# A change to a kernel

A Trainium2 kernel in Tile for eight cores. Each change is traced through the code before it is run; then its result is given, and at the end why.

## The inputs

From the reference program:

~~~python
D_MODEL = 1024
BATCH = 1
SEQ = 512
DEPTH = 2
N_A_LAYERS = DEPTH // 2
N_B_LAYERS = DEPTH - N_A_LAYERS
HEAD_DIM = 64
N_FOX_HEADS = 12
FOX_WIDTH = N_FOX_HEADS * HEAD_DIM
N_DIFF_HEADS = 6
DIFF_QK_WIDTH = N_DIFF_HEADS * 2 * HEAD_DIM
DIFF_V_WIDTH = N_DIFF_HEADS * 2 * HEAD_DIM
N_MEM = 256
N_MEM_HEADS = 4
MEM_WIDTH = N_MEM_HEADS * HEAD_DIM
MIX_WIDTH = FOX_WIDTH + MEM_WIDTH
A_IN_WIDTH = 3 * FOX_WIDTH + N_FOX_HEADS + MEM_WIDTH
B_IN_WIDTH = DIFF_QK_WIDTH + MEM_WIDTH
SHARED_KV_WIDTH = DIFF_QK_WIDTH + DIFF_V_WIDTH
D_FF = -(-8 * D_MODEL // (3 * 256)) * 256
BLOCK_Q = 128
ROPE_THETA = 10000.0
NORM_EPS = 1e-6
kernel_name = "yoco_fox_diffattn_hybrid"
_drawn_inputs = setup_float32
def setup_float32(seed: int = 0) -> dict:
    key = jax.random.key(0)
    ks = jax.random.split(key, 20)
    def nrm(k, shape, fan_in):
        return jax.random.normal(k, shape, jnp.float32) * (fan_in ** -0.5)
    def gain(k, shape):
        return 1.0 + 0.02 * jax.random.normal(k, shape, jnp.float32)
    return {
        "x": jax.random.normal(ks[0], (BATCH, SEQ, D_MODEL), jnp.float32),
        "mem": jax.random.normal(ks[1], (BATCH, N_MEM, D_MODEL), jnp.float32),
        "attn_norm_g": gain(ks[2], (DEPTH, D_MODEL)),
        "mem_norm_g": gain(ks[3], (DEPTH, D_MODEL)),
        "w_mem_kv": nrm(ks[4], (DEPTH, D_MODEL, 2 * MEM_WIDTH), D_MODEL),
        "w_out": nrm(ks[5], (DEPTH, MIX_WIDTH, D_MODEL), MIX_WIDTH),
        "ffn_norm_g": gain(ks[6], (DEPTH, D_MODEL)),
        "w_gate_up": nrm(ks[7], (DEPTH, D_MODEL, 2 * D_FF), D_MODEL),
        "w_down": nrm(ks[8], (DEPTH, D_FF, D_MODEL), D_FF),
        "a_w_in": nrm(ks[9], (N_A_LAYERS, D_MODEL, A_IN_WIDTH), D_MODEL),
        "a_b_f": jax.random.uniform(ks[10], (N_A_LAYERS, N_FOX_HEADS), jnp.float32, 1.0, 4.0),
        "b_w_in": nrm(ks[11], (N_B_LAYERS, D_MODEL, B_IN_WIDTH), D_MODEL),
        "b_lambda_q1": 0.1 * jax.random.normal(ks[12], (N_B_LAYERS, HEAD_DIM), jnp.float32),
        "b_lambda_k1": 0.1 * jax.random.normal(ks[13], (N_B_LAYERS, HEAD_DIM), jnp.float32),
        "b_lambda_q2": 0.1 * jax.random.normal(ks[14], (N_B_LAYERS, HEAD_DIM), jnp.float32),
        "b_lambda_k2": 0.1 * jax.random.normal(ks[15], (N_B_LAYERS, HEAD_DIM), jnp.float32),
        "b_subln_g": gain(ks[16], (N_B_LAYERS, 2 * HEAD_DIM)),
        "kv_norm_g": gain(ks[17], (D_MODEL,)),
        "w_kv_shared": nrm(ks[18], (D_MODEL, SHARED_KV_WIDTH), D_MODEL),
        "final_norm_g": gain(ks[19], (D_MODEL,)),
    }
def setup_float32(seed=0):
    import zlib
    import numpy as np
    out = dict(_drawn_inputs(seed))
    spreads = {}
    factors = {'attn_norm_g': 3.397,
     'mem_norm_g': 8.0,
     'b_lambda_q2': 200.0,
     'b_subln_g': 100.36,
     'kv_norm_g': 4.323,
     'final_norm_g': 22.816,
     'ffn_norm_g': 3.648,
     'b_lambda_q1': 2.736}
    for name, (base, spread) in spreads.items():
        noise = np.random.default_rng([zlib.crc32(name.encode()), seed]).standard_normal(out[name].shape)
        drawn = base * np.exp(spread * noise) if base else spread * noise
        out[name] = jnp.asarray(drawn.astype(out[name].dtype))
    for name, factor in factors.items():
        out[name] = (out[name] * factor).astype(out[name].dtype)
    return out
def setup_inputs():
    return {k: jnp.asarray(v).astype(jnp.bfloat16) for k, v in setup_float32(0).items()}
~~~

## The kernel

This version passes the check below.

~~~python
import math
import numpy as np
import ml_dtypes
from concourse import mybir
import concourse.bass as bass
BF = mybir.dt.bfloat16
HF = mybir.dt.float16
F32 = mybir.dt.float32
ALU = mybir.AluOpType
ACT = mybir.ActivationFunctionType
AX = mybir.AxisListType
ds = bass.ds
EPS = 1e-6
G8 = [list(range(8))]
LAMBDA_INIT = 0.8 - 0.6 * math.exp(-0.3)
NEG = -1e30
def input_shard_spec():
    return {"x": (None, ("core_a", "core_b", "hbm"), None)}
def _consts():
    bf = ml_dtypes.bfloat16
    ident = np.eye(128, dtype=np.float32)
    perm = np.zeros((128, 128), np.float32)
    for i in range(128):
        perm[i ^ 32, i] = 1.0
    q = np.arange(128)
    tri = np.where(q[:, None] >= q[None, :], 0.0, NEG).astype(np.float32)
    uo = np.where(q[:, None] <= q[None, :], 1.0, 0.0).astype(np.float32)
    cb = np.concatenate([ident, perm, tri, uo], axis=1).astype(bf)
    msk = np.zeros((2, 128, 256), np.float32)
    for e in range(2):
        rows = 64 * (q // 32) + 32 * e + (q % 32)
        msk[e] = np.where(rows[:, None] >= np.arange(256)[None, :], 0.0, NEG)
    sel = np.zeros((8, 76, 256), np.float32)
    for c in range(8):
        p, e = c // 2, c % 2
        for o in (0, 64):
            sel[c, o + 3 * p + 2 * e, :128] = 1.0
            sel[c, o + 3 * p + 1, 128:] = 1.0
    inv = np.power(10000.0, -np.arange(32, dtype=np.float64) * (2.0 / 64))
    ang = np.arange(512, dtype=np.float64)[None, :] * inv[np.arange(128) % 32][:, None]
    sgn = np.where((np.arange(128) % 64) < 32, -1.0, 1.0)[:, None]
    rope = np.concatenate([np.cos(ang), np.sin(ang) * -sgn], axis=1).astype(np.float32)
    return cb, msk.astype(bf), sel.astype(bf), rope
def kernel(tc, ins, outs):
    nc = tc.nc
    V, S, T, P = nc.vector, nc.scalar, nc.tensor, nc.gpsimd
    out = outs[0]
    cb_d, msk_d, sel_d, rope_d = [
        nc.inline_tensor(a, name=n) for a, n in zip(_consts(), ("cst_cb", "cst_msk", "cst_sel", "cst_rope"))
    ]
    pid = nc.partition_id()
    e_ = pid % 2
    p_ = pid // 2
    own = p_ * 3 + e_ * 2
    sh = p_ * 3 + 1
    ET = mybir.EngineType
    from contextlib import ExitStack
    with ExitStack() as st:
        cp = st.enter_context(tc.sbuf_pool(name="cp", bufs=1))
        wk = st.enter_context(tc.sbuf_pool(name="wk", bufs=2))
        pp = st.enter_context(tc.psum_pool(name="pp", bufs=8))
        st.enter_context(tc.manual_schedule(engines={ET.PE, ET.SP, ET.Activation, ET.DVE, ET.Pool}))
        def ps(shape=(128, 512), dt=F32):
            return pp.tile(list(shape), dt, name="ps", tag="ps")
        def sb(shape, dt, name, **kw):
            return cp.tile(list(shape), dt, name=name, **kw)
        def load(dst, src, eng=None):
            return (eng or nc.sync).dma_start(out=dst, in_=src)
        def wcols(dst, w, off, n):
            return load(dst, w[:, ds(off, n)].rearrange("(k p) c -> p k c", p=128))
        def gate(dma, inst):
            tc.add_manual_dep(dma.ins, inst.ins.name, mybir.DependencyInfo(mybir.DependencyClass.Sync, mybir.DependencyReason.DATA),
                              reason="loads leave the DMA queues to the exchanges")
        x = ins["x"][0]
        wa = ins["a_w_in"][0]
        xo = sb([64, 1024], BF, "xo")
        load(xo[:], x[:, :])
        cb = sb([128, 512], BF, "cb")
        load(cb[:, 0:128], cb_d[:, 0:128])
        gr0 = sb([8, 128], BF, "gr0")
        load(gr0[:], ins["attn_norm_g"][0].rearrange("(a b) -> a b", b=128))
        S.preload_act_table_set("natural_log_exp_and_others")
        bfb = sb([128, 12], BF, "bfb")
        load(bfb[:], ins["a_b_f"][0:1, :].to_broadcast([128, 12]), nc.scalar)
        ident, perm, tri, upper = cb[:, 0:128], cb[:, 128:256], cb[:, 256:384], cb[:, 384:512]
        WV = sb([128, 8, 140], BF, "WVa")
        WK = sb([128, 8, 128], BF, "WKa")
        WQ = sb([128, 8, 128], BF, "WQa")
        load(WV[:, :, 128:140], wa[:, 2304:2316].rearrange("(k p) c -> p k c", p=128))
        mn = sb([128, 2, 1024], BF, "mn")
        load(mn[:], ins["mem"][0].rearrange("(t p) c -> p t c", p=128))
        wcols(WK[:, :, 0:64], wa, own * 64 + 768, 64)
        wcols(WK[:, :, 64:128], wa, sh * 64 + 768, 64)
        epst = sb([128, 1], F32, "epst")
        V.memset(epst[:], EPS)
        wz = sb([128, 512], BF, "wz")
        V.memset(wz[:], 0.0)
        ones = sb([128, 128], BF, "ones")
        V.memset(ones[:], 1.0 / 1024)
        one512 = sb([128, 384], BF, "one512")
        P.memset(one512[:], 1.0)
        ones32 = sb([128, 64], F32, "ones32")
        P.memset(ones32[:], 1.0)
        one1 = sb([1, 1], F32, "one1")
        P.memset(one1[:], 1.0)
        crow = sb([76, 512], HF, "crow")
        P.memset(crow[:], 0.0)
        id16 = sb([128, 128], HF, "id16")
        P.tensor_copy(id16[:], ident)
        def warm(n, cols=512):
            o = ps()
            for _ in range(n):
                T.matmul(o[:, 0:cols], wz[:, 0:128], wz[:, 0:cols], start=True, stop=True)
        def rstd_of(dst, ms):
            S.activation(dst, ms, ACT.Ln, bias=epst[0:dst.shape[0], :])
            return S.activation(dst, dst, ACT.Exp, scale=-0.5)
        AL = "R p S f -> S p R f"
        XT = [sb([128, 4, 2, 8, 64], HF, "XT0", tag="X0")]
        hT = sb([128, 2, 4, 8, 64], HF, "hT", tag="X1")
        RB = [sb([128, 8, 64], F32, f"RB{i}") for i in range(4)]
        RSt = [sb([128, 4, 8, 2, 64], HF, "RS0", tag="RS")]
        warm(3)
        ssx = sb([64, 2], F32, "ssx")
        jk = [wk.tile([64, 512], BF, name=f"jk{i}", tag="b512", bufs=6) for i in range(2)]
        S.activation(jk[0][:], xo[:, 0:512], ACT.Square, scale=1.0 / 32, accum_out=ssx[:, 0:1])
        V.scalar_tensor_tensor(jk[1][:], xo[:, 512:1024], 1.0 / 1024, xo[:, 512:1024], ALU.mult, ALU.mult, accum_out=ssx[:, 1:2])
        g0p = ps((128, 8), BF)
        T.transpose(g0p[:], gr0[:], ident[0:8, 0:8])
        warm(4)
        g0 = sb([128, 8], F32, "g0")
        rx = sb([64, 1], F32, "rx")
        V.tensor_tensor(rx[:], ssx[:, 0:1], ssx[:, 1:2], ALU.add)
        rstd_of(rx[:], rx[:])
        V.tensor_copy(g0[:], g0p[:])
        xh = sb([64, 1024], HF, "xh")
        V.tensor_scalar(xh[:], xo[:], rx[:], None, ALU.mult)
        pt = ps((128, 8, 64), HF)
        for k in range(8):
            T.transpose(pt[:, k, :], xh[:, k * 128:(k + 1) * 128], id16[0:64, 0:64])
        hs = sb([128, 2, 4, 64], HF, "hs")
        with tc.collective(replica_groups=G8, shared_outs=[hT[:]], sems=2) as cc:
            for h in range(2):
                hsi = V.tensor_tensor(hs[:, h], pt[:, 4 * h:4 * h + 4, :], g0[:, 4 * h:4 * h + 4].unsqueeze(2).to_broadcast([128, 4, 64]), ALU.mult)
                i0 = cc.remote_dma_broadcast_einops(hT[:, h], hs[:, h], remote_sem=cc.sems[h], repeat="R p k f -> S p k R f")
                cc.wait_inc(cc.sems[h], i0, acquire=[hT[:, h]])
        gate(wcols(WQ[:, :, 0:64], wa, own * 64, 64), hsi)
        wcols(WQ[:, :, 64:128], wa, sh * 64, 64)
        load(cb[:, 128:512], cb_d[:, 128:512])
        gr = sb([64, 128], BF, "gr")
        GI = dict(a0=0, a1=8, m0=16, m1=24, f0=32, f1=40, kv=48, fin=56)
        for i, n in enumerate(("attn_norm_g", "mem_norm_g", "ffn_norm_g")):
            load(gr[16 * i:16 * i + 16, :], ins[n][:, :].rearrange("l (a b) -> (l a) b", b=128))
        for i, n in enumerate(("kv_norm_g", "final_norm_g")):
            load(gr[48 + 8 * i:56 + 8 * i, :], ins[n][:].rearrange("(a b) -> a b", b=128))
        sel = sb([76, 256], BF, "sel")
        load(sel[:], sel_d[ds(pid, 1), :, :].rearrange("a p c -> p (a c)"))
        msk = sb([128, 256], BF, "msk")
        load(msk[:], msk_d[ds(e_, 1), :, :].rearrange("a p c -> p (a c)"))
        wcols(WV[:, :, 0:64], wa, own * 64 + 1536, 64)
        wcols(WV[:, :, 64:128], wa, sh * 64 + 1536, 64)
        WMK = [sb([128, 8, 128], BF, f"wmk{l}") for l in range(2)]
        WM = sb([128, 8, 64], BF, "WMa")
        def load_wmk(l):
            wcols(WMK[l][:, :, 0:64], ins["w_mem_kv"][l], p_ * 64, 64)
            wcols(WMK[l][:, :, 64:128], ins["w_mem_kv"][l], p_ * 64 + 256, 64)
        load_wmk(0)
        wcols(WM[:], wa, p_ * 64 + 2316, 64)
        load_wmk(1)
        WOa = sb([128, 8, 1024], BF, "WOa", tag="WO")
        wo = ins["w_out"][0]
        wo12 = wo[0:768, :].rearrange("(p m d) c -> m d p c", m=3, d=64)
        for h in range(2):
            load(WOa[0:64, 4 * h:4 * h + 4:2, :], wo12[0, :, 2 * h:2 * h + 2, :])
            load(WOa[0:64, 4 * h + 1:4 * h + 4:2, :], wo12[2, :, 2 * h:2 * h + 2, :])
            load(WOa[64:128, 2 * h:2 * h + 2, :], wo12[1, :, 2 * h:2 * h + 2, :])
            load(WOa[64:128, 4 + 2 * h:6 + 2 * h, :], wo[768 + 128 * h:896 + 128 * h, :].rearrange("(t p) c -> p t c", p=64))
        MJ = (128, 128, 96)
        GU = [sb([128, 8, 704], BF, f"GU{l}") for l in range(2)]
        WD = [sb([128, 3, 1024], BF, f"WD{l}") for l in range(2)]
        def load_gu(l, ks=(0, 4)):
            w = ins["w_gate_up"][l]
            return [load(GU[l][:, k:k + 4, 352 * h:352 * h + 352],
                         w[128 * k:128 * k + 512, ds(pid * 352 + 2816 * h, 352)].rearrange("(k p) c -> p k c", p=128))
                    for k in ks for h in range(2)]
        def load_wd(l):
            w = ins["w_down"][l]
            load(WD[l][:, 0:2, :], w[ds(pid * 352, 256), :].rearrange("(j p) c -> p j c", p=128))
            load(WD[l][0:96, 2, :], w[ds(pid * 352 + 256, 96), :])
        load_gu(0)
        wb, wkv = ins["b_w_in"][0], ins["w_kv_shared"]
        WKb = sb([128, 8, 128], BF, "WKb")
        WQb = sb([128, 8, 128], BF, "WQb")
        WMb = sb([128, 8, 64], BF, "WMb")
        WVb = sb([128, 8, 256], BF, "WVb")
        CR = sb([128, 512], F32, "CR")
        SR = sb([128, 512], F32, "SR")
        def load_b():
            first = wcols(WVb[:, :, 0:128], wkv, (own // 2) * 128 + 768, 128)
            wcols(WVb[:, :, 128:256], wkv, (sh // 2) * 128 + 768, 128)
            wcols(WKb[:, :, 0:64], wkv, own * 64, 64)
            wcols(WKb[:, :, 64:128], wkv, sh * 64, 64)
            wcols(WQb[:, :, 0:64], wb, own * 64, 64)
            wcols(WQb[:, :, 64:128], wb, sh * 64, 64)
            wcols(WMb[:], wb, p_ * 64 + 768, 64)
            return first
        sg = sb([128, 1], BF, "sg")
        lam4 = sb([128, 4, 64], BF, "lam4")
        def load_small():
            load(CR[:], rope_d[:, 0:512])
            load(SR[:], rope_d[:, 512:1024])
            load(sg[:], ins["b_subln_g"][0].rearrange("(a b) -> a b", b=1))
            for i, n in enumerate(("b_lambda_q1", "b_lambda_k1", "b_lambda_q2", "b_lambda_k2")):
                load(lam4[:, i, :], ins[n][0:1, :].to_broadcast([128, 64]))
        WOb = None
        def load_wob():
            wo1 = ins["w_out"][1]
            first = None
            for h in range(6):
                d = load(WOb[:, h, :], wo1[128 * h:128 * h + 128, :])
                first = first or d
            for h in range(2):
                load(WOb[64 * h:64 * h + 64, 6:8, :], wo1[768 + 128 * h:896 + 128 * h, :].rearrange("(t p) c -> p t c", p=64))
            return first
        def bcast_rows(rs, n):
            o = ps((n, 128 * len(rs)))
            for t, r in enumerate(rs):
                d = wk.tile([128, 128], F32, name="d32", bufs=2)
                V.tensor_scalar(d[:], ident, r[:], None, ALU.mult)
                T.matmul(o[:, 128 * t:128 * t + 128], ones32[:, 0:n], d[:], start=True, stop=True)
            return o
        MT = sb([128, 8, 256], BF, "MT")
        rm = []
        def tr8(src, idn, dt):
            pt = ps((128, 8, 128), dt)
            for k in range(8):
                T.transpose(pt[:, k, :], src[:, k * 128:(k + 1) * 128], idn)
            return pt
        def pre_mem_t(t):
            pt = tr8(mn[:, t, :], ident, BF)
            d = MT[:, :, 128 * t:128 * t + 128]
            junk = wk.tile([128, 1024], BF, name="junk", bufs=2)
            ss = wk.tile([128, 1], F32, name="ss", bufs=2)
            r_ = sb([128, 1], F32, f"rm{t}")
            if t:
                S.copy(d, pt[:])
                V.scalar_tensor_tensor(junk[:], mn[:, t, :], 1.0 / 1024, mn[:, t, :], ALU.mult, ALU.mult, accum_out=ss[:])
            else:
                V.tensor_copy(d, pt[:])
                S.activation(junk[:], mn[:, t, :], ACT.Square, scale=1.0 / 32, accum_out=ss[:])
            rstd_of(r_[:], ss[:])
            rm.append(r_)
        warm(1)
        pre_mem_t(0)
        pre_mem_t(1)
        warm(4)
        def hk(k):
            return hT[:, k // 4, k % 4]
        kps, fps = ps((128, 8, 64)), ps((128, 4, 12))
        for h in range(2):
            for t in range(4):
                for k in range(4 * h, 4 * h + 4):
                    T.matmul(fps[:, t, :], hk(k)[:, 2 * t:2 * t + 2, :], WV[:, k, 128:140],
                             start=(k == 0 and t == 0), stop=(k == 7), skip_group_check=True)
            for k in range(4 * h, 4 * h + 4):
                T.matmul(kps[:], WK[:, k, :], hk(k), start=(k == 0), stop=(k == 7))
        zf = sb([128, 4, 12], F32, "zf")
        V.tensor_tensor(zf[:], fps[:], bfb[:].unsqueeze(1).to_broadcast([128, 4, 12]), ALU.add)
        az = sb([128, 48], F32, "az")
        zff = zf[:].rearrange("p a b -> p (a b)")
        S.activation(az[:], zff, ACT.Abs)
        S.activation(az[:], az[:], ACT.Exp, scale=-1.0)
        S.activation(az[:], az[:], ACT.Ln, bias=1.0)
        zm = sb([128, 48], F32, "zm")
        V.tensor_scalar(zm[:], zff, -1.0, 0.0, ALU.mult, ALU.max)
        KTa = sb([128, 512], HF, "KTa")
        S.copy(KTa[:], kps[:].rearrange("p a b -> p (a b)"))
        nlf = sb([128, 48], F32, "nlf")
        V.tensor_tensor(nlf[:], zm[:], az[:], ALU.add)
        nlh = sb([128, 4, 12], HF, "nlh")
        nhf = nlh[:].rearrange("p a b -> p (a b)")
        V.tensor_copy(nhf, nlf[:])
        nll = sb([128, 4, 12], HF, "nll")
        V.tensor_tensor(nll[:].rearrange("p a b -> p (a b)"), nlf[:], nhf, ALU.subtract)
        ncs = ps((12, 512))
        for b in range(4):
            for i, w in enumerate((nlh, nll)):
                T.matmul(ncs[:, 128 * b:128 * b + 128], w[:, b, :], upper, start=(b == 0 and i == 0), stop=(b == 3 and i == 1), skip_group_check=True)
                if b < 3:
                    T.matmul(ncs[:, 128 * b + 128:512], w[:, b, :], one512[:, 0:384 - 128 * b], start=False, stop=False, skip_group_check=True)
        def proj(w, n, rhs_of, N=512, shape=None):
            o = ps((n, N) if shape is None else shape)
            for k in range(8):
                T.matmul(o[:], w[:, k, 0:n], rhs_of(k), start=(k == 0), stop=(k == 7))
            return o
        qps = proj(WQ, 128, hk, shape=(128, 8, 64))
        S.copy(crow[0:12, :], ncs[:])
        V.tensor_tensor(crow[64:76, :], ncs[:], crow[0:12, :], ALU.subtract)
        QOa = sb([64, 512], HF, "QOa")
        V.tensor_scalar(QOa[:], qps[0:64].rearrange("p a b -> p (a b)"), 0.125, None, ALU.mult)
        QSa = sb([128, 8, 32], HF, "QSa")
        V.tensor_scalar(QSa[64:128], qps[64:128, :, ds(e_ * 32, 32)], 0.125, None, ALU.mult)
        Va = sb([128, 4, 128], HF, "Va")
        def v_tile(t):
            v = ps((128, 128))
            for k in range(8):
                T.matmul(v[:], hk(k)[:, 2 * t:2 * t + 2, :], WV[:, k, 0:128], start=(k == 0), stop=(k == 7))
            (S.copy if t % 2 else V.tensor_copy)(Va[:, t, :], v[:])
        def sub32(ap):
            return ap.rearrange("p (b s) -> p b s", s=64)[:, :, ds(e_ * 32, 32)]
        class Tile_:
            pass
        def mk_tile(q, kT, nk, biases, vof, dv, part0, evac):
            a = Tile_()
            a.q, a.kT, a.nk, a.biases, a.vof, a.dv, a.p0, a.evac = q, kT, nk, biases, vof, dv, part0, evac
            return a
        def st_scores(a):
            nk = a.nk
            a.s = s = ps()
            T.matmul(s[:, 0:nk], a.q, a.kT, start=True, stop=not a.biases)
            for i, (l, r, c0) in enumerate(a.biases):
                T.matmul(s[:, c0:nk], l, r, start=False, stop=(i == len(a.biases) - 1))
        def st_max(a):
            nk, s = a.nk, a.s
            a.nm = wk.tile([128, 1], F32, name="nm", bufs=6)
            V.tensor_reduce(a.nm[:], s[:, 0:nk], AX.X, ALU.max, negate=True)
            a.pr = wk.tile([128, 512], HF, name="pr", bufs=4)
            a.rs = wk.tile([128, 1], F32, name="rsum", bufs=6)
            S.activation(a.pr[:, 0:nk], s[:, 0:nk], ACT.Exp, bias=a.nm[:], accum_out=a.rs[:])
        def st_diag(a):
            V.reciprocal(a.rs[:], a.rs[:])
            a.dg = wk.tile([128, 128], HF, name="dg", bufs=4)
            V.tensor_scalar(a.dg[:], id16[:], a.rs[:], None, ALU.mult)
        def st_transpose(a, i):
            nk = a.nk
            pt = ps()
            for b in range(nk // 128):
                T.matmul(pt[:, 128 * b:128 * b + 128], a.pr[:, 128 * b:128 * b + 128], a.dg[:], start=True, stop=True)
            a.pT = wk.tile([128, 512], HF, name="pT", bufs=3)
            S.copy(a.pT[:, 0:nk], pt[:, 0:nk])
        def st_av(a, i):
            nb = a.nk // 128
            y = ps((128, 128))
            yv = y[a.p0:a.p0 + a.dv, :]
            for b in range(nb):
                T.matmul(yv, a.vof(b), a.pT[:, 128 * b:128 * b + 128], start=(b == 0), stop=(b == nb - 1))
            a.done = a.evac(yv, S if i % 2 else V)
        def attention(tiles, depth=1):
            n = len(tiles)
            def scores(i):
                if i < n:
                    st_scores(tiles[i])
            for i in range(depth):
                scores(i)
            for i in range(n + 4):
                if i < n:
                    if tiles[i].pre:
                        tiles[i].pre()
                    scores(i + depth)
                    st_max(tiles[i])
                if 0 <= i - 1 < n:
                    st_diag(tiles[i - 1])
                if 0 <= i - 2 < n:
                    st_transpose(tiles[i - 2], i)
                if 0 <= i - 3 < n:
                    st_av(tiles[i - 3], i)
        Tile_.pre = None
        def cpy(eng, dst, src):
            if eng is S:
                return S.copy(dst, src)
            return V.tensor_copy(dst, src)
        YO = sb([64, 8, 64], HF, "YO")
        YS = sb([128, 8, 2, 32], HF, "YS")
        def evac_sh(dst):
            return lambda y, eng: cpy(eng, dst, y.rearrange("p (b i) -> p b i", i=32))
        def evac_own(Y, t):
            return lambda y, eng: cpy(eng, Y[:, 2 * t:2 * t + 2, :], y.rearrange("p (s f) -> p s f", f=64))
        MQh = sb([64, 256], HF, "MQh")
        MQl = sb([64, 256], HF, "MQl")
        mkh = [sb([64, 256], HF, f"mk{l}") for l in range(2)]
        mkl0 = sb([64, 256], HF, "mkl0")
        mv = [sb([128, 2, 64], HF, f"mv{l}") for l in range(2)]
        gall = sb([128, 64], F32, "gall")
        gq = sb([128, 8], F32, "gq")
        Rm = sb([64, 256], F32, "Rm")
        wkh = sb([128, 8, 64], HF, "wkh")
        wkl = sb([128, 8, 64], HF, "wkl")
        def pre_gains():
            gps = ps((128, 64), BF)
            T.transpose(gps[:], gr[:], ident[0:64, 0:64])
            V.tensor_copy(gall[:], gps[:])
            V.tensor_scalar(gq[:], gall[:, 8:16], 0.125, None, ALU.mult)
        def gain_b(o, n):
            return gall[:, o:o + 8].unsqueeze(2).to_broadcast([128, 8, n])
        def pre_mq():
            mps = proj(WM, 64, lambda k: hk(k)[:, :, ds(e_ * 32, 32)], shape=(64, 8, 32))
            mf = mps[:].rearrange("p a b -> p (a b)")
            S.activation(MQh[:], mf, ACT.Copy, scale=0.125)
            V.scalar_tensor_tensor(MQl[:], mf, 0.125, MQh[:], ALU.mult, ALU.subtract)
        def pre_wk():
            w32 = sb([128, 8, 64], F32, "wk32")
            P.tensor_tensor(w32[:], WMK[0][:, :, 0:64], gain_b(GI["m0"], 64), ALU.mult)
            P.tensor_copy(wkh[:], w32[:])
            P.tensor_tensor(wkl[:], w32[:], wkh[:], ALU.subtract)
            fold(WMK[0], "m0", P, slice(64, 128))
            fold(WMK[1], "m1", P)
        def fold(w, g, eng=P, cols=slice(None)):
            g_ = gq if g == "q" else gall
            o = 0 if g == "q" else GI[g]
            h = w[:].bitcast(HF)
            n = w[:, 0, cols].shape[1]
            eng.tensor_tensor(h[:, :, cols], w[:, :, cols], g_[:, o:o + 8].unsqueeze(2).to_broadcast([128, 8, n]), ALU.mult)
            return h
        def memk_mm(l, kp, ws, ks):
            for k in ks:
                for i, w in enumerate(ws):
                    T.matmul(kp[:], w[:, k, 0:64], MT[:, k, :], start=(k + i == 0), stop=(k == 7 and i == len(ws) - 1))
        def memk_end(l, kp):
            wh = WMK[l][:].bitcast(HF)
            if l == 0:
                k32 = sb([64, 256], F32, "mk32")
                V.tensor_tensor(k32[:], kp[:], Rm[:], ALU.mult)
                S.copy(mkh[0][:], k32[:])
                V.tensor_tensor(mkl0[:], k32[:], mkh[0][:], ALU.subtract)
            else:
                V.tensor_tensor(mkh[1][:], kp[:], Rm[:], ALU.mult)
            vp = ps((128, 2, 64))
            for t in range(2):
                for k in range(8):
                    T.matmul(vp[:, t, :], MT[:, k, 128 * t:128 * t + 128], wh[:, k, 64:128], start=(k == 0), stop=(k == 7))
            for t in range(2):
                S.activation(mv[l][:, t, :], vp[:, t, :], ACT.Copy, scale=rm[t][:])
        memk = {}
        def pre_memk0(stage):
            if stage == 0:
                memk["p"] = ps((64, 256))
            if stage < 2:
                memk_mm(0, memk["p"], [wkh, wkl], range(4 * stage, 4 * stage + 4))
            if stage == 1:
                Rp = bcast_rows(rm, 64)
                V.tensor_copy(Rm[:], Rp[:])
                memk_end(0, memk["p"])
        def memk1():
            kp = ps((64, 256))
            memk_mm(1, kp, [WMK[1][:].bitcast(HF)], range(8))
            memk_end(1, kp)
        tl = []
        for t in (3, 2, 1, 0):
            nk = 128 * (t + 1)
            tl.append(mk_tile(QOa[:, 128 * t:128 * t + 128], KTa[0:64, 0:nk], nk,
                              [(sel[:, 0:128], crow[:, 0:nk], 0), (ident, tri, nk - 128)],
                              lambda b: Va[:, b, 0:64], 64, 0, evac_own(YO, t)))
        qs = QSa[64:128].rearrange("p b i -> p (b i)")
        for t in (1, 0):
            nk = 256 * (t + 1)
            tl.append(mk_tile(qs[:, 128 * t:128 * t + 128], KTa[64:128, 0:nk], nk,
                              [(sel[:, 128:256], crow[:, 0:nk], 0), (ident, msk[:], nk - 256)],
                              lambda b: Va[:, b, 64:128], 64, 64, evac_sh(YS[64:128, 4 * t:4 * t + 4, 0, :])))
        for t in range(2):
            qsl = slice(128 * t, 128 * t + 128)
            tl.append(mk_tile(MQh[:, qsl], mkh[0][:], 256, [(MQl[:, qsl], mkh[0][:], 0), (MQh[:, qsl], mkl0[:], 0)],
                              lambda b: mv[0][:, b, :], 64, 64, evac_sh(YS[64:128, 4 * t:4 * t + 4, 1, :])))
        pre_gains()
        pre_wk()
        def pre1():
            v_tile(0)
            v_tile(1)
        def pre2():
            v_tile(2)
            v_tile(3)
        tl[1].pre = pre1
        tl[2].pre = pre2
        tl[3].pre = pre_mq
        tl[4].pre = lambda: pre_memk0(0)
        tl[5].pre = lambda: pre_memk0(1)
        attention(tl)
        Z = sb([128, 8, 64], HF, "Z")
        xoT = sb([128, 8, 64], BF, "xoT")
        def gather_piece(cc, sem, j, pcs, resid, xf, xb, XT_, ssp, goff, tag):
            xfj = xf[:, 2 * j:2 * j + 2, :]
            if goff is None:
                V.tensor_tensor(xb[:, j], pcs, resid, ALU.add)
            else:
                V.tensor_tensor(xfj, pcs, resid, ALU.add)
                V.tensor_tensor(xb[:, j], xfj, gall[:, goff + 2 * j:goff + 2 * j + 2].unsqueeze(2).to_broadcast([128, 2, 64]), ALU.mult)
            inc = cc.remote_dma_broadcast_einops(XT_[:, j], xb[:, j], remote_sem=sem, repeat="R p k f -> S p k R f")
            cc.wait_inc(sem, inc, acquire=[XT_[:, j]])
            if goff is None:
                V.tensor_tensor(xfj, pcs, resid, ALU.add)
            sq = wk.tile([128, 2, 64], BF, name="sq", bufs=4)
            S.activation(sq[:], xfj, ACT.Square)
            return sq
        def ss_piece(ssp, sq, j):
            for k in range(2):
                T.matmul(ssp[:], ones, sq[:, k, :], start=(j + k == 0), stop=(j == 3 and k == 1))
        last_r = [None]
        def rstd_send(cc, sem, ssp, RB_, name):
            ra = sb([128, 64], F32, name)
            last_r[0] = rstd_of(ra[:], ssp[:])
            inc = cc.remote_dma_broadcast_einops(RB_[:], ra[:], remote_sem=sem, repeat="R p f -> S p R f")
            cc.wait_inc(sem, inc, acquire=[RB_[:]])
        def residual_and_gather(cc, sems, name, wout, resid, XT_, RB_, goff):
            xf = sb([128, 8, 64], F32, f"{name}f", tag="xf", bufs=2)
            xb = sb([128, 4, 2, 64], HF, f"{name}b", tag="xb", bufs=2)
            ssp = ps((128, 64))
            sqs = []
            for j in range(4):
                o = wout(j)
                sqs.append(gather_piece(cc, sems[j], j, o[:], resid[:, 2 * j:2 * j + 2, :], xf, xb, XT_, ssp, goff, name))
                if j:
                    ss_piece(ssp, sqs[j - 1], j - 1)
            ss_piece(ssp, sqs[3], 3)
            rstd_send(cc, sems[4], ssp, RB_, f"{name}r")
            return xf
        def ffn(cc, sems, l, name, XT_, RB_, resid, XTn, RBn, goff, mid=None, fill=lambda j, h: None):
            A = [wk.tile([128, 8, 64], HF, name=f"act{j}", bufs=1) for j in range(3)]
            def gu_mm(g, u, j, k):
                m = MJ[j]
                r = XT_[:, k // 2, k % 2]
                T.matmul(g[:], GU[l][:, k, 128 * j:128 * j + m], r, start=(k == 0), stop=(k == 7))
                T.matmul(u[:], GU[l][:, k, 352 + 128 * j:352 + 128 * j + m], r, start=(k == 0), stop=(k == 7))
            def g_act(g, j):
                m = MJ[j]
                gs = wk.tile([128, 8, 64], F32, name="gs", tag="f512", bufs=4)
                V.tensor_tensor(gs[0:m], g[:], RB_[0:m], ALU.mult)
                sl = wk.tile([128, 8, 64], HF, name="sl", tag="b512", bufs=6)
                S.activation(sl[0:m], gs[0:m], ACT.Silu)
                return sl
            def u_act(u, sl, j):
                m = MJ[j]
                us = wk.tile([128, 8, 64], HF, name="us", tag="b512", bufs=6)
                V.tensor_tensor(us[0:m], u[:], RB_[0:m], ALU.mult)
                V.tensor_tensor(A[j][0:m], sl[0:m], us[0:m], ALU.mult)
            if mid:
                mid()
            gu = [(ps((MJ[j], 8, 64)), ps((MJ[j], 8, 64))) for j in range(2)]
            for kk in range(0, 8, 2):
                for j in range(2):
                    for k in (kk, kk + 1):
                        gu_mm(*gu[j], j, k)
            for j in range(2):
                u_act(gu[j][1], g_act(gu[j][0], j), j)
            m = MJ[2]
            g2, u2 = ps((m, 8, 64)), ps((m, 8, 64))
            for w0, o in ((0, g2), (352, u2)):
                for k in range(8):
                    T.matmul(o[:], GU[l][:, k, w0 + 256:w0 + 352], XT_[:, k // 2, k % 2], start=(k == 0), stop=(k == 7))
            u_act(u2, g_act(g2, 2), 2)
            S.preload_act_table_set("natural_log_exp_and_others")
            xf = sb([128, 8, 64], F32, f"{name}f", tag="xf", bufs=2)
            xb = sb([128, 4, 2, 64], HF, f"{name}b", tag="xb", bufs=2)
            PD = sb([128, 4, 8, 2, 64], HF, f"PD{l}", tag="PD")
            RS = RSt[l]
            dn = [None] * 8
            def down(m, js):
                if dn[m] is None:
                    dn[m] = ps((128, 8, 64))
                for j in js:
                    T.matmul(dn[m][:], WD[l][0:MJ[j], j, 128 * m:128 * m + 128], A[j][0:MJ[j]], start=(j == 0), stop=(j == 2))
            def down_out(m):
                d = PD[:, m // 2, :, m % 2, :]
                if m in (1, 3, 5):
                    V.tensor_copy(d, dn[m][:])
                else:
                    S.copy(d, dn[m][:])
                if m % 2:
                    j = m // 2
                    f = lambda ap: ap.rearrange("p r m f -> p r (m f)")
                    inc = cc.remote_dma_broadcast_einops(f(RS[:, j]), f(PD[:, j]), remote_sem=sems[j], rearrange=AL)
                    cc.wait_inc(sems[j], inc, acquire=[RS[:, j]])
            sqs = []
            ssp = [None]
            def reduce_piece(j):
                o = ps((128, 2, 64))
                for r in range(8):
                    T.matmul(o[:], id16[:], RS[:, j, r], start=(r == 0), stop=(r == 7))
                if ssp[0] is None:
                    ssp[0] = ps((128, 64))
                sqs.append(gather_piece(cc, sems[4 + j], j, o[:], resid[:, 2 * j:2 * j + 2, :], xf, xb, XTn, ssp[0], goff, name))
            for m in range(4):
                down(m, (0, 1))
            for m in range(4):
                down(m, (2,))
                down_out(m)
            for m in range(4, 6):
                down(m, (0, 1, 2))
                down_out(m)
            reduce_piece(0)
            for m in range(6, 8):
                down(m, (0, 1, 2))
                down_out(m)
            reduce_piece(1)
            ss_piece(ssp[0], sqs[0], 0)
            reduce_piece(2)
            ss_piece(ssp[0], sqs[1], 1)
            fill(0, 0)
            reduce_piece(3)
            ss_piece(ssp[0], sqs[2], 2)
            ss_piece(ssp[0], sqs[3], 3)
            rstd_send(cc, sems[8], ssp[0], RBn, f"{name}r")
            fill(0, 1)
            for j in range(1, 4):
                fill(j, 0)
                fill(j, 1)
            return xf
        def wout_a(j):
            o = ps((128, 2, 64))
            for mm in range(2):
                m = 2 * j + mm
                for t in range(8):
                    T.matmul(o[:, mm, :], WOa[:, t, 128 * m:128 * m + 128], Z[:, t, :], start=(t == 0), stop=(t == 7))
            return o
        pt = ps((128, 8, 64), BF)
        for k in range(8):
            T.transpose(pt[:, k, :], xo[:, k * 128:(k + 1) * 128], ident[0:64, 0:64])
        S.copy(xoT[:], pt[:])
        with tc.collective(replica_groups=G8, shared_outs=[Z[:], XT[0][:], RB[0][:]], sems=7) as cc:
            i2 = cc.remote_dma_broadcast_einops(Z[0:64], YO[:], remote_sem=cc.sems[1], rearrange=AL)
            cc.wait_inc(cc.sems[1], i2, acquire=[Z[0:64]])
            i1 = cc.remote_dma_broadcast_einops(Z[64:128].rearrange("p (t r) f -> p t (r f)", t=2), YS[64:128], remote_sem=cc.sems[0],
                                                rearrange="R p S t i -> S p t (R i)")
            cc.wait_inc(cc.sems[0], i1, acquire=[Z[64:128]])
            memk1()
            x1f = residual_and_gather(cc, cc.sems[2:7], "x1", wout_a, xoT, XT[0], RB[0], GI["f0"])
        gate(load_b(), last_r[0])
        load_wd(0)
        load_small()
        WKbh = fold(WKb, "kv")
        WQbh = fold(WQb, "q")
        WMbh = fold(WMb, "q")
        WVbh = WVb[:].bitcast(HF)
        def fold_v():
            for k in range(8):
                S.activation(WVbh[:, k, :], WVb[:, k, :], ACT.Copy, scale=gall[:, GI["kv"] + k:GI["kv"] + k + 1])
        XT.append(sb([128, 4, 2, 8, 64], HF, "XT1", tag="X1"))
        bp = {}
        def proj_b(j, half):
            if not bp:
                bp["k"], bp["q"], bp["m"] = ps((128, 8, 64)), ps((128, 8, 64)), ps((64, 8, 32))
                bp["v"] = [ps((128, 2, 256)) for _ in range(2)]
            X = XT[1]
            for w, o in ((WKbh, bp["k"]), (WQbh, bp["q"])) if half == 0 else ():
                for k in (2 * j, 2 * j + 1):
                    T.matmul(o[:], w[:, k, :], X[:, j, k % 2], start=(k == 0), stop=(k == 7))
            if half == 0:
                return
            for k in (2 * j, 2 * j + 1):
                T.matmul(bp["m"][:], WMbh[:, k, :], X[:, j, k % 2, :, ds(e_ * 32, 32)], start=(k == 0), stop=(k == 7))
            for k in (2 * j, 2 * j + 1):
                for t in range(4):
                    T.matmul(bp["v"][t // 2][:, t % 2, :], X[:, j, k % 2, 2 * t:2 * t + 2, :], WVbh[:, k, :],
                             start=(k == 0 and t % 2 == 0), stop=(k == 7), skip_group_check=True)
        with tc.collective(replica_groups=G8, shared_outs=[XT[1][:], RB[1][:], RSt[0][:]], sems=9) as cc:
            x2f = ffn(cc, cc.sems, 0, "x2", XT[0], RB[0], x1f, XT[1], RB[1], None, mid=fold_v, fill=proj_b)
        R2 = RB[1]
        WOb = sb([128, 8, 1024], BF, "WOb", tag="WO")
        gate(load_wob(), last_r[0])
        load_gu(1)
        load_wd(1)
        lt = sb([128, 2, 64], F32, "lt")
        lv = lam4[:].rearrange("p (a b) d -> p a b d", b=2)
        P.tensor_tensor(lt[:], lv[:, :, 0, :], lv[:, :, 1, :], ALU.mult)
        ls = sb([128, 2], F32, "ls")
        V.tensor_reduce(ls[:], lt[:], AX.X, ALU.add)
        S.activation(ls[:], ls[:], ACT.Exp)
        nlam = sb([128, 1], F32, "nlam")
        V.tensor_tensor(nlam[:], ls[:, 1:2], ls[:, 0:1], ALU.subtract)
        V.tensor_scalar(nlam[:], nlam[:], -LAMBDA_INIT, None, ALU.add)
        sgf = sb([128, 1], F32, "sgf")
        V.tensor_scalar(sgf[:], sg[:], 1.0 - LAMBDA_INIT, None, ALU.mult)
        R2f = R2[:].rearrange("p r f -> p (r f)")
        def cols_of(R_, name):
            Rf = R_[:].rearrange("p r f -> p (r f)")
            rcp = ps((128, 4))
            for t in range(4):
                T.matmul(rcp[:, t:t + 1], Rf[0:1, 128 * t:128 * t + 128], one1[:], start=True, stop=True)
            RC = sb([128, 4], F32, name)
            V.tensor_copy(RC[:], rcp[:])
            return RC
        KTb = sb([128, 512], HF, "KTb")
        QOb = sb([64, 512], HF, "QOb")
        QSb = sb([128, 8, 32], HF, "QSb")
        MQb = sb([64, 8, 32], HF, "MQb")
        Vb = sb([128, 4, 256], HF, "Vb")
        rots = []
        for raw in (bp["k"], bp["q"]):
            rf = raw[:].rearrange("p a b -> p (a b)")
            t1 = wk.tile([128, 512], HF, name="t1", tag="b512", bufs=6)
            V.tensor_tensor(t1[:], rf, CR[:], ALU.mult)
            t2 = wk.tile([128, 512], HF, name="t2", tag="b512", bufs=6)
            V.tensor_tensor(t2[:], rf, SR[:], ALU.mult)
            rot = ps()
            T.matmul(rot[:], id16[:], t1[:], start=True, stop=False)
            T.matmul(rot[:], perm, t2[:], start=False, stop=True)
            rots.append(rot)
        V.tensor_tensor(MQb[:], bp["m"][:], R2[0:64, :, ds(e_ * 32, 32)], ALU.mult)
        V.tensor_tensor(KTb[:], rots[0][:], R2f, ALU.mult)
        V.tensor_tensor(QSb[64:128], sub32(rots[1][64:128, :]), R2[64:128, :, ds(e_ * 32, 32)], ALU.mult)
        V.tensor_tensor(QOb[:], rots[1][0:64, :], R2f[0:64], ALU.mult)
        def v_scale():
            RC = cols_of(R2, "RC")
            for t in range(4):
                S.activation(Vb[:, t, :], bp["v"][t // 2][:, t % 2, :], ACT.Copy, scale=RC[:, t:t + 1])
        YOb = sb([128, 8, 64], HF, "YOb")
        YSb = sb([128, 8, 32], HF, "YSb")
        YMb = sb([64, 8, 32], HF, "YMb")
        mqb = MQb[:].rearrange("p b i -> p (b i)")
        tl = []
        for t in range(2):
            tl.append(mk_tile(mqb[:, 128 * t:128 * t + 128], mkh[1][:], 256, [], lambda b: mv[1][:, b, :], 64, 0,
                              evac_sh(YMb[:, 4 * t:4 * t + 4, :])))
        qs = QSb[64:128].rearrange("p b i -> p (b i)")
        for t in (1, 0):
            nk = 256 * (t + 1)
            tl.append(mk_tile(qs[:, 128 * t:128 * t + 128], KTb[64:128, 0:nk], nk, [(ident, msk[:], nk - 256)],
                              lambda b: Vb[:, b, 128:256], 128, 0, evac_sh(YSb[:, 4 * t:4 * t + 4, :])))
        for t in (3, 2, 1, 0):
            nk = 128 * (t + 1)
            tl.append(mk_tile(QOb[:, 128 * t:128 * t + 128], KTb[0:64, 0:nk], nk, [(ident, tri, nk - 128)],
                              lambda b: Vb[:, b, 0:128], 128, 0, evac_own(YOb, t)))
        tl[2].pre = v_scale
        attention(tl)
        XT.append(sb([128, 4, 2, 8, 64], HF, "XT2", tag="X0"))
        ZO = sb([128, 8, 64], HF, "ZO")
        ZS = sb([128, 4, 64], HF, "ZS")
        ZM = sb([64, 4, 64], HF, "ZM")
        with tc.collective(replica_groups=G8, shared_outs=[ZO[:], ZS[:], ZM[:], XT[2][:], RB[2][:]], sems=8) as cc:
            i0 = cc.remote_dma_broadcast_einops(ZM[:].rearrange("p r f -> p (r f)"), YMb[:], remote_sem=cc.sems[0], rearrange="R p S i -> S p (R i)")
            cc.wait_inc(cc.sems[0], i0, acquire=[ZM[:]])
            i1 = cc.remote_dma_broadcast_einops(ZS[:].rearrange("p r f -> p (r f)"), YSb[:], remote_sem=cc.sems[1], rearrange="R p S i -> S p (R i)")
            cc.wait_inc(cc.sems[1], i1, acquire=[ZS[:]])
            i2 = cc.remote_dma_broadcast_einops(ZO[:], YOb[:], remote_sem=cc.sems[2], rearrange=AL)
            cc.wait_inc(cc.sems[2], i2, acquire=[ZO[:]])
            ZM2 = sb([128, 2, 64], HF, "ZM2")
            V.tensor_copy(ZM2[0:64], ZM[:, 0:2, :])
            V.tensor_copy(ZM2[64:128], ZM[:, 2:4, :])
            wob = []
            for j in range(4):
                o = ps((128, 2, 64))
                for mm in range(2):
                    m = 2 * j + mm
                    for t in range(2):
                        T.matmul(o[:, mm, :], WOb[:, 6 + t, 128 * m:128 * m + 128], ZM2[:, t, :], start=(mm + t == 0), stop=False, skip_group_check=True)
                wob.append(o)
            warm(4)
            yd = sb([128, 6, 64], F32, "yd")
            zo = ZO[:].rearrange("p (u c) f -> p u c f", c=4)
            zs = ZS[:].rearrange("p (u c) f -> p u c f", c=2)
            ydv = yd[:].rearrange("p (u c) f -> p u c f", c=3)
            for u in range(2):
                V.scalar_tensor_tensor(ydv[:, u, 0, :], zs[:, u, 0, :], nlam[:], zo[:, u, 0, :], ALU.mult, ALU.add)
                V.scalar_tensor_tensor(ydv[:, u, 1, :], zo[:, u, 2, :], nlam[:], zo[:, u, 1, :], ALU.mult, ALU.add)
                V.scalar_tensor_tensor(ydv[:, u, 2, :], zo[:, u, 3, :], nlam[:], zs[:, u, 1, :], ALU.mult, ALU.add)
            YN = sb([128, 6, 64], HF, "YN")
            ysb = sb([128, 6, 64], BF, "ysb")
            yr = sb([128, 6, 64], F32, "yr")
            hv = [slice(0, 3), slice(3, 6)]
            f2 = lambda t, h: t[:, hv[h], :]
            yss = []
            for h in range(2):
                S.activation(f2(ysb, h), f2(yd, h), ACT.Square, scale=math.sqrt(8.0))
                y_ = ps((128, 3, 64))
                T.matmul(y_[:], ones[:], f2(ysb, h), start=True, stop=True)
                yss.append(y_)
            for h in range(2):
                rstd_of(f2(yr, h), yss[h][:])
                V.scalar_tensor_tensor(f2(YN, h), f2(yd, h), sgf[:], f2(yr, h), ALU.mult, ALU.mult)
            def wout_b(j):
                o = wob[j]
                for mm in range(2):
                    m = 2 * j + mm
                    for t in range(6):
                        T.matmul(o[:, mm, :], WOb[:, t, 128 * m:128 * m + 128], YN[:, t, :], start=False, stop=(t == 5), skip_group_check=True)
                return o
            x3f = residual_and_gather(cc, cc.sems[3:8], "x3", wout_b, x2f, XT[2], RB[2], GI["f1"])
        XF = sb([128, 4, 2, 8, 64], HF, "XF", tag="X1")
        RSt.append(sb([128, 4, 8, 2, 64], HF, "RS1", tag="RS"))
        with tc.collective(replica_groups=G8, shared_outs=[XF[:], RB[3][:], RSt[1][:]], sems=9) as cc:
            ffn(cc, cc.sems, 1, "x4", XT[2], RB[2], x3f, XF, RB[3], GI["fin"])
        FO = sb([128, 4, 1024], BF, "FO", tag="X0")
        pts = [ps((128, 8, 128), HF) for _ in range(4)]
        for j in range(4):
            for t in range(4):
                for k in (2 * j, 2 * j + 1):
                    T.transpose(pts[t][:, k, :], XF[:, j, k % 2, 2 * t:2 * t + 2, :].rearrange("p a b -> p (a b)"), id16[:])
        RF = cols_of(RB[3], "RF")
        for t in range(4):
            pf = pts[t][:].rearrange("p a b -> p (a b)")
            V.tensor_scalar(FO[:, t, 0:640], pf[:, 0:640], RF[:, t:t + 1], None, ALU.mult)
            S.activation(FO[:, t, 640:1024], pf[:, 640:1024], ACT.Copy, scale=RF[:, t:t + 1])
            nc.sync.dma_start(out=out[0, 128 * t:128 * t + 128, :], in_=FO[:, t, :])
~~~

## The check

Each version is built for the chip and then run in the instruction-level simulator with its race detector on. The run must end, and the outputs must be finite and agree with the reference within bounds. A version can fail by a data race, a semaphore race, a deadlock, NaN or inf, wrong values, a read of memory that it has not written, or a refusal by the build. The simulator fills memory that was never written with NaN and refuses most reads of bytes that still belong to an earlier tile. Tile gives a tile its slot at its first write; tiles of one tag take their slots in the order in which the code first writes them, while other ready work may be reordered; a deadlock over slots is found when the kernel is built.

## Change 1, to the kernel above

~~~diff
--- before.py
+++ after.py
@@ -106,6 +106,8 @@
         crow = sb([76, 512], HF, "crow")
         P.memset(crow[:], 0.0)
         id16 = sb([128, 128], HF, "id16")
+        ones16 = sb([128, 128], HF, "ones16")
+        P.memset(ones16[:], 1.0)
         P.tensor_copy(id16[:], ident)
         def warm(n, cols=512):
             o = ps()
@@ -304,7 +306,7 @@
             v = ps((128, 128))
             for k in range(8):
                 T.matmul(v[:], hk(k)[:, 2 * t:2 * t + 2, :], WV[:, k, 0:128], start=(k == 0), stop=(k == 7))
-            (S.copy if t % 2 else V.tensor_copy)(Va[:, t, :], v[:])
+            S.copy(Va[:, t, :], v[:])
         def sub32(ap):
             return ap.rearrange("p (b s) -> p b s", s=64)[:, :, ds(e_ * 32, 32)]
         class Tile_:
@@ -319,61 +321,64 @@
             T.matmul(s[:, 0:nk], a.q, a.kT, start=True, stop=not a.biases)
             for i, (l, r, c0) in enumerate(a.biases):
                 T.matmul(s[:, c0:nk], l, r, start=False, stop=(i == len(a.biases) - 1))
+            a.t = t = ps()
+            for b in range(nk // 128):
+                o = t[:, 128 * b:128 * b + 128]
+                T.matmul(o, a.kT[:, 128 * b:128 * b + 128], a.q, start=(b == 0), stop=False, skip_group_check=True)
+                for l, r, c0 in a.biases:
+                    c = 128 * b - c0
+                    if c >= 0:
+                        T.matmul(o, r[:, c:c + 128], l, start=False, stop=False, skip_group_check=True)
         def st_max(a):
-            nk, s = a.nk, a.s
             a.nm = wk.tile([128, 1], F32, name="nm", bufs=6)
-            V.tensor_reduce(a.nm[:], s[:, 0:nk], AX.X, ALU.max, negate=True)
-            a.pr = wk.tile([128, 512], HF, name="pr", bufs=4)
-            a.rs = wk.tile([128, 1], F32, name="rsum", bufs=6)
-            S.activation(a.pr[:, 0:nk], s[:, 0:nk], ACT.Exp, bias=a.nm[:], accum_out=a.rs[:])
-        def st_diag(a):
-            V.reciprocal(a.rs[:], a.rs[:])
+            V.tensor_reduce(a.nm[:], a.s[:, 0:a.nk], AX.X, ALU.max, negate=True)
             a.dg = wk.tile([128, 128], HF, name="dg", bufs=4)
-            V.tensor_scalar(a.dg[:], id16[:], a.rs[:], None, ALU.mult)
-        def st_transpose(a, i):
+            V.tensor_scalar(a.dg[:], id16[:], a.nm[:], None, ALU.mult)
+        def st_exp(a):
             nk = a.nk
-            pt = ps()
-            for b in range(nk // 128):
-                T.matmul(pt[:, 128 * b:128 * b + 128], a.pr[:, 128 * b:128 * b + 128], a.dg[:], start=True, stop=True)
+            T.matmul(a.t[:, 0:nk], ones16[:], a.dg[:].unsqueeze(1).to_broadcast([128, nk // 128, 128]), start=False, stop=True,
+                     skip_group_check=True)
             a.pT = wk.tile([128, 512], HF, name="pT", bufs=3)
-            S.copy(a.pT[:, 0:nk], pt[:, 0:nk])
+            S.activation(a.pT[:, 0:nk], a.t[:, 0:nk], ACT.Exp)
         def st_av(a, i):
             nb = a.nk // 128
-            y = ps((128, 128))
-            yv = y[a.p0:a.p0 + a.dv, :]
-            for b in range(nb):
-                T.matmul(yv, a.vof(b), a.pT[:, 128 * b:128 * b + 128], start=(b == 0), stop=(b == nb - 1))
-            a.done = a.evac(yv, S if i % 2 else V)
-        def attention(tiles, depth=1):
+            y = ps((128, 2, 128))
+            yv = y[a.p0:a.p0 + a.dv]
+            for h in range(2):
+                for b in range(nb):
+                    T.matmul(yv[:, h, :], ones16[:, 0:a.dv] if h else a.vof(b), a.pT[:, 128 * b:128 * b + 128],
+                             start=(b + h == 0), stop=(b == nb - 1), skip_group_check=True)
+            sm = wk.tile([128, 128], F32, name="sm", bufs=3)[a.p0:a.p0 + a.dv]
+            V.reciprocal(sm, yv[:, 1, :])
+            if i % 2:
+                ys = wk.tile([128, 128], F32, name="ys", bufs=3)[a.p0:a.p0 + a.dv]
+                S.copy(ys, yv[:, 0, :])
+                a.evac(ys, sm, P)
+            else:
+                a.evac(yv[:, 0, :], sm, V)
+        def attention(tiles):
             n = len(tiles)
-            def scores(i):
-                if i < n:
-                    st_scores(tiles[i])
-            for i in range(depth):
-                scores(i)
-            for i in range(n + 4):
+            st_scores(tiles[0])
+            for i in range(n + 2):
                 if i < n:
                     if tiles[i].pre:
                         tiles[i].pre()
-                    scores(i + depth)
                     st_max(tiles[i])
+                if i + 1 < n:
+                    st_scores(tiles[i + 1])
+                if i < n:
+                    st_exp(tiles[i])
                 if 0 <= i - 1 < n:
-                    st_diag(tiles[i - 1])
-                if 0 <= i - 2 < n:
-                    st_transpose(tiles[i - 2], i)
-                if 0 <= i - 3 < n:
-                    st_av(tiles[i - 3], i)
+                    st_av(tiles[i - 1], i)
         Tile_.pre = None
-        def cpy(eng, dst, src):
-            if eng is S:
-                return S.copy(dst, src)
-            return V.tensor_copy(dst, src)
         YO = sb([64, 8, 64], HF, "YO")
         YS = sb([128, 8, 2, 32], HF, "YS")
         def evac_sh(dst):
-            return lambda y, eng: cpy(eng, dst, y.rearrange("p (b i) -> p b i", i=32))
+            f = lambda ap: ap.rearrange("p (b i) -> p b i", i=32)
+            return lambda y, s, eng: eng.tensor_tensor(dst, f(y), f(s), ALU.mult)
         def evac_own(Y, t):
-            return lambda y, eng: cpy(eng, Y[:, 2 * t:2 * t + 2, :], y.rearrange("p (s f) -> p s f", f=64))
+            f = lambda ap: ap.rearrange("p (s f) -> p s f", f=64)
+            return lambda y, s, eng: eng.tensor_tensor(Y[:, 2 * t:2 * t + 2, :], f(y), f(s), ALU.mult)
         MQh = sb([64, 256], HF, "MQh")
         MQl = sb([64, 256], HF, "MQl")
         mkh = [sb([64, 256], HF, f"mk{l}") for l in range(2)]
@@ -461,14 +466,10 @@
                               lambda b: mv[0][:, b, :], 64, 64, evac_sh(YS[64:128, 4 * t:4 * t + 4, 1, :])))
         pre_gains()
         pre_wk()
-        def pre1():
-            v_tile(0)
-            v_tile(1)
-        def pre2():
-            v_tile(2)
-            v_tile(3)
-        tl[1].pre = pre1
-        tl[2].pre = pre2
+        def pre_v():
+            for t in range(4):
+                v_tile(t)
+        tl[1].pre = pre_v
         tl[3].pre = pre_mq
         tl[4].pre = lambda: pre_memk0(0)
         tl[5].pre = lambda: pre_memk0(1)
~~~

### Trace

1. Hunks, in order.
 - `ones16` [128,128] fp16 is added, with a Pool memset before the `id16` copy.
 - `v_tile` always evacuates with `S.copy`.
 - `st_scores` gains a second bank `a.t` (tag "ps") for transposed scores.
 - `st_max` now makes `dg` = id16 × nm; `st_diag`, `st_transpose`, `pr` and `rsum` go.
 - `st_exp` adds the row maximum by matmul and takes Exp into `pT`.
 - `st_av` makes `y` (128,2,128), adds row sums, `sm` and `ys`, and evacuates by `tensor_tensor` on DVE or Pool.
 - `attention` has a new order; `cpy` goes; the evac lambdas take `(y, s, eng)`; `pre_v` replaces `pre1`/`pre2`.

2. Transposed algebra. `T.matmul(o, a.kT[...], a.q)` gives o[k,q] = K·Q. A bias with `l`=sel, `r`=crow gives sum over p of crow[p,k]·sel[p,q], which is the old term transposed. With `l`=ident, `r`=tri it gives tri[q,k]. Own tile t=3: nk=512, c0=384, so b=0..2 have c<0 and skip tri, and b=3 has c=0. Shared tile t=1: nk=512, c0=256, so b=2 and 3 use `msk` columns 0 and 128. Memory tiles: c0=0 for both extra terms, so b=0,1 use `mkh` and `mkl0` columns 0 and 128. The blocks match `s[:, c0:nk]`.

3. Do accumulation bits hold in `a.t`? It is [128,512] fp32, one 2 KiB bank. Only b=0's first matmul has `start=True`; the Trainium skill's PSUM page says that clears the whole bank's bits on the written quadrants. Here M=128, all four. Blocks b=1..3 find clear bits and overwrite, then their biases add. `st_exp`'s matmul has `start=False` over 0:nk, where every bit is set, so it adds.

4. The maximum term: out[k,q] = sum over p of 1·dg[p,q] = nm[q]. The moving operand is `dg` repeated nk/128 times with step 0, for 128 to 512 columns. The output is 2-D (`a.t[:, 0:nk]`) and the operand 3-D with the same element count. The passing code has 3-D stationary operands against flat outputs, as in `v_tile`, but no 3-D moving one against a flat output. The hardware has only access patterns of equal count; no printed line refuses this. It remains a small builder risk.

5. Does fp16 `dg` spoil the values? Layer A's maxima include the cumulative forget term, some hundreds over 512 keys (gain 3.4, bias 1 to 4). Spacing at 512 to 1024 is 0.5, so the error is at most 0.25 and Exp stays below about 1.3. Memory and layer-B scores are of order 100. The same shift enters numerator and `ones16` sum, so it cancels; the sum stays well above zero, so `V.reciprocal` gives no inf. Masked entries are -1e30 in fp32 and Exp gives 0. Off-diagonal `dg` entries are 0 × finite.

6. `st_av`: for p0=64, dv=64, outputs lie on partitions 64:128. First matmul h=0,b=0 starts and clears the bank in quadrants 2 and 3. Columns 128:256 (h=1) begin with clear bits, overwrite at b=0 and add afterwards. `yv[:, 1, :]` repeats each query's sum in every output partition, so the product is elementwise. Only written partitions are read.

7. Legality of evacuation. DVE takes `yv[:, 0, :]` from PSUM and `sm` from SBUF: one PSUM input. On odd i, ScalarE first copies to `ys` in SBUF, and Pool multiplies `ys` and `sm`, neither in PSUM. `sm` and `ys` are sliced at `a.p0`, matching `YS[64:128,...]`, `YO`, `YOb`, `YSb` and `YMb`. Free shapes: (4,32) or (2,64) from 128.

8. Can `V.reciprocal` and `S.copy` collide in the `y` bank? They read the same bank and quadrants on two engines, which the skill's PSUM page counts as a collision. Tile serializes any same-bank pair of two engines within one tensor, and both reads are of tile `y`. That orders them.

9. Row tiles in one bank. Layer-A shared tiles use rows 64:128 for K·Q, then 76 rows from 0, then 128 rows. The row groups overlap, so these are not disjoint row tiles running at once; the new interleave per block has the same overlaps.

10. Producers before readers, layer A. i=1: `pre_v` writes `Va`, then `st_av(tiles[0])`. i=3: `pre_mq` writes MQh, MQl. i=5: `pre_memk0(1)` writes mkh, mkl0 and mv before `st_scores(tiles[6])`, which is issued later in that same trip; mv is read at i=7. Layer B: `v_scale` at i=2, first `Vb` reader `st_av(tiles[2])` at i=3. The last trip, i=n, runs `st_av(tiles[n-1])`; i=n+1 does nothing.

11. PSUM slots, eight. Attention's own live tiles: `s`,`t` of i, `s`,`t` of i+1, one `y`, plus at most `p`, `Rp`, `vp` at i=5, when `s6`,`t6` are not yet written. Layer B at i=2: two `bp["v"]`, s2, t2, y0, rcp, so six. All releases precede the next need: `s(i)` is read by `st_max` and `t(i-1)` by `st_exp` before later first writes on PE. The old code already kept `bp["v"]` alive across many allocations, so a fixed ring is not what decides. No cycle arises.

12. Rotating SBUF. `pT` has 3 slots; pT(i) is written with only pT(i-1) still unread. `dg` 4, `nm` 6, `sm` and `ys` 3 each. Space: 4 × 1024 bytes of `pr` go; 6 × 512 plus 256 arrive, a net decrease. Pool's evacuations are queued after `pre_wk`'s folds, whose weight loads are not gated on attention, so Pool drains. The exchange of `YO`/`YS` reads those tiles, which gives Tile the dependency on Pool writes.

13. Leftovers: `cpy`, `st_diag` and `st_transpose` have no remaining callers; both `attention(tl)` calls use one argument. `accum_out` is gone, so no low-precision accumulation appears.

14. Weighing: no certain fault was found. The riskiest new access is the accumulation of `ones16`×`dg` into `a.t`; values are closed by the bit rule and `start=(b == 0)`, while its flat-output form leaves a little doubt about a build refusal. The forecast is a pass.

Verdict before the run: it passes the check (chance of passing: 82 in 100).

### Result

The version passed the check.

## Why change 1 passed

A near version read memory that it had not written, or went out of bounds:

~~~text
concourse.bass_interp.WorkerFailure: Worker process crashed during simulation: 1 (exit code 1), 2 (exit code 1), 3 (exit code 1), 4 (exit code 1), 5 (exit code 1), 6 (exit code 1), 7 (exit code 1), 8 (exit code 1)
Worker 1 raised RuntimeError: Attempt to read data for sbuf tensor Va_373 (id: 72) accessed memory that's uninitialized
(The other workers' errors are in this exception's `raised`, and on stderr.)
~~~

From that version to this one:

~~~diff
--- before.py
+++ after.py
@@ -350,6 +350,11 @@
                              start=(b + h == 0), stop=(b == nb - 1), skip_group_check=True)
             sm = wk.tile([128, 128], F32, name="sm", bufs=3)[a.p0:a.p0 + a.dv]
-            S.copy(sm, yv[:, 1, :])
-            a.done = a.evac(yv[:, 0, :], sm)
+            V.reciprocal(sm, yv[:, 1, :])
+            if i % 2:
+                ys = wk.tile([128, 128], F32, name="ys", bufs=3)[a.p0:a.p0 + a.dv]
+                S.copy(ys, yv[:, 0, :])
+                a.evac(ys, sm, P)
+            else:
+                a.evac(yv[:, 0, :], sm, V)
         def attention(tiles):
             n = len(tiles)
@@ -370,8 +375,9 @@
         YS = sb([128, 8, 2, 32], HF, "YS")
         def evac_sh(dst):
-            return lambda y, s: V.tensor_tensor(dst, y.rearrange("p (b i) -> p b i", i=32), s.rearrange("p (b i) -> p b i", i=32), ALU.divide)
+            f = lambda ap: ap.rearrange("p (b i) -> p b i", i=32)
+            return lambda y, s, eng: eng.tensor_tensor(dst, f(y), f(s), ALU.mult)
         def evac_own(Y, t):
-            return lambda y, s: V.tensor_tensor(Y[:, 2 * t:2 * t + 2, :], y.rearrange("p (s f) -> p s f", f=64),
-                                                s.rearrange("p (s f) -> p s f", f=64), ALU.divide)
+            f = lambda ap: ap.rearrange("p (s f) -> p s f", f=64)
+            return lambda y, s, eng: eng.tensor_tensor(Y[:, 2 * t:2 * t + 2, :], f(y), f(s), ALU.mult)
         MQh = sb([64, 256], HF, "MQh")
         MQl = sb([64, 256], HF, "MQl")
@@ -461,12 +467,8 @@
         pre_gains()
         pre_wk()
-        def pre1():
-            v_tile(0)
-            v_tile(1)
-        def pre2():
-            v_tile(2)
-            v_tile(3)
-        tl[1].pre = pre1
-        tl[2].pre = pre2
+        def pre_v():
+            for t in range(4):
+                v_tile(t)
+        tl[1].pre = pre_v
         tl[3].pre = pre_mq
         tl[4].pre = lambda: pre_memk0(0)
~~~

The easiest place to break was the earlier read of `Va`. The old pipeline issued `st_av(tiles[i - 3], i)`, so the first tile's product came in trip 3, after `pre1` in trip 1 and `pre2` in trip 2. The new `attention` issues `st_av(tiles[i - 1], i)`, so that product comes in trip 1.

That tile is t=3 with nk=512, hence nb=4, and `a.vof(b)` reads `Va[:, 0, 0:64]` to `Va[:, 3, 0:64]`. The near version still had `tl[2].pre = pre2`, so blocks 2 and 3 were not written until trip 2. Its message names tensor `Va_373` as uninitialized; blocks 2 and 3 follow from the code, since the message prints no indices.

Here `tl[1].pre = pre_v` runs `v_tile(t)` for all four blocks at the top of trip 1, before that trip's `st_av`. The deciding rule is the code's issue order together with the message: a read issued before anything has written its bytes has no producer to depend on, and the simulator refuses such a read of `Va` as uninitialized.

Another change of form, adding the negated maximum in `a.t`, holds through `start=(b == 0)`: one clear for the bank, then overwrite and add, as the PSUM page states.

On a chip. No chip run of this version is shown, and a pass in the simulator leaves that open.

The trace in hindsight. Step 10 decided it: `pre_v` writes all of `Va` in trip 1 before `st_av(tiles[0])`. It did not compare this with the old distance of three trips.

Step 13 is false as worded: "`accum_out` is gone". It left the attention code only; it still stands in the two `ssx` statistics and in both branches of `pre_mem_t`.

Step 11's ground against a fixed ring does not hold. In the old code only six further `ps` tiles are first written between `bp["v"]` and its read in `v_scale` (two `rot`, three `s` and `rcp`), and a fixed ring of eight would allow that too. This version first writes ten there, which a fixed ring would not allow, so the pass itself bears out the conclusion.

The result settles step 4's doubt, for build and simulator: the 3-D step-0 moving operand against the flat `a.t[:, 0:nk]` is accepted. It also settles that step 5's fp16 maximum keeps the values within bounds; its "some hundreds" and "order 100" were estimates.

To carry over. When a software pipeline is shortened, recount for each consumer the trip in which it now issues and check that every hook writing its operands, here all four blocks of `Va`, is issued before it.
